# A change to a kernel

A Trainium2 kernel in raw Bass. Each change is traced through the code before it is run; then its result is given, and at the end why.

## The inputs

From the reference program:

~~~python
D_MODEL = 1024
BATCH = 1
SEQ = 256
DEPTH = 2
POOL_WINDOWS = (2, 4, 8, 16)
POOL_GROUP = 128
POOL_WIDTH = POOL_GROUP * len(POOL_WINDOWS)
ATTN_HEADS = 8
HEAD_DIM = 64
ATTN_WIDTH = ATTN_HEADS * HEAD_DIM
MOBA_BLOCK = 256
MOBA_TOPK = 3
Q_CHUNK = 64
RNN_BLOCKS = 10
RNN_BLOCK = 128
RNN_WIDTH = RNN_BLOCKS * RNN_BLOCK
RNN_CONV = 4
RG_C = 8.0
D_FF = 2816
FFN_CONV = 3
EPS = 1e-6
NEG_INF = -1e30
N_EVEN = (DEPTH + 1) // 2
N_ODD = DEPTH // 2
PLE_DIM = 256
Q_BLOCK = 128
MLA_HEADS = 8
MLA_Q_RANK = 256
MLA_KV_RANK = 128
MLA_NOPE = 64
MLA_ROPE = 32
MLA_V = 64
ROPE_THETA = 10000.0
DIFF_HEADS = 4
DIFF_QK = 64
DIFF_V = 128
WIN_HEADS = 8
WIN_KV_HEADS = 2
WIN_GROUP = WIN_HEADS // WIN_KV_HEADS
WIN_HEAD_DIM = 64
WINDOW = 128
N_ALIBI = DIFF_HEADS + WIN_HEADS
N_BRANCH = 3
BRANCH_WIDTH = 512
CONV_WIDTH = 3
IN_COLS = sum(IN_SPLITS)
_drawn_inputs = setup_inputs
def setup_inputs(seed=0):
    out = dict(first_inputs(seed))
    for name, value in second_inputs(seed + 1).items():
        if name != "x":
            out[name + "_2"] = value
    return out
def setup_inputs(seed=0):
    import zlib
    import numpy as np
    out = dict(_drawn_inputs(seed))
    spreads = {}
    factors = {'pa_q_gain': 4.505,
     'pa_k_gain': 4.939,
     'rg_b_a': 8.0,
     'rg_b_x': 8.0,
     'ffn_conv_b': 3.988,
     'g_q_lora_2': 8.0,
     'g_kv_lora_2': 8.0,
     'g_mla_q_2': 8.0,
     'g_mla_k_2': 8.0,
     'g_diff_q_2': 3.311,
     'g_diff_k_2': 3.445,
     'lam_q1_2': 9.197,
     'lam_q2_2': 8.0,
     'lam_k2_2': 5.05,
     'g_diff_out_2': 3.131,
     'g_win_q_2': 8.0,
     'g_win_k_2': 8.0,
     'conv_b_2': 5.702,
     'g_ple_2': 2.692,
     'g_ple_in_2': 7.198}
    for name, (base, spread) in spreads.items():
        noise = np.random.default_rng([zlib.crc32(name.encode()), seed]).standard_normal(out[name].shape)
        drawn = base * np.exp(spread * noise) if base else spread * noise
        out[name] = jnp.asarray(drawn.astype(out[name].dtype))
    for name, factor in factors.items():
        out[name] = (out[name] * factor).astype(out[name].dtype)
    return out
~~~

## The kernel

This version passes the check below. Parts that the changes do not touch are left out, as marked.

~~~python
from contextlib import ExitStack
import concourse.bass as bass
from concourse import mybir
ALU = mybir.AluOpType
ACT = mybir.ActivationFunctionType
AX = mybir.AxisListType
F32 = mybir.dt.float32
F32R = mybir.dt.float32r
I32 = mybir.dt.int32
P = 128
S = 256
D = 1024
# ... lines 13 to 36 left out
def kind(stage):
    return stage.rstrip("01") if stage != "pa" else "pa"
# ... lines 39 to 59 left out
def build(nc, W, XT, CON, CON0, VEC, PW, RW, PE_T, POSR, POSC, LAM, OUT, stages=STAGES):
# ... lines 61 to 64 left out
    with ExitStack() as ctx:
# ... lines 66 to 69 left out
        bank = [ctx.enter_context(nc.psum_tensor(f"bank{i}", [P, 512], F32)) for i in range(8)]
        raw = sb("raw", [P, NRAW, UW])
        w_hi = sb("w_hi", [P, NW, UW], F32R)
        esink = sb("esink", [P, 8, 2])
# ... lines 74 to 82 left out
        h_hi = sb("h_hi", [P, DT, S], F32R)
# ... lines 84 to 91 left out
        lg = sb("lg", [P, 2, 512])
        pt = sb("pt", [P, 2, 512])
        ot = sb("ot", [P, 2, 512])
# ... lines 95 to 98 left out
        sums = sb("sums", [P, 24, 2])
        nsink = small[:, 1:9]
        rec = sb("rec", [P, 4, 2])
# ... lines 102 to 126 left out
        names = """con_in gain_in vec_in pos_in pa_in pool_in rg_in pe_in out_done
            setup geo_trig geo_ready lam_exp rgc_act rgc_ready
            pick_in spread_in mask_in picked hi_done lo_done w_used
            x_up sq_ready sq_sum st_done rms_done rinv_done hhi_done h_ready scaled
# ... lines 131 to 137 stand in the diff
            emb_ev est_sum est_done erms pehi pe_ready
            first_hi first_lo second_hi second_lo
            act_chain dve_chain pool_chain""".split()
        sems = {n: sem(n) for n in names}
# ... lines 142 to 146 left out
        class Chain:
# ... lines 148 to 155 left out
            def leave(self, count):
                assert self.n - self.n0 == self.k, (self.n - self.n0, self.k)
                self.n = self.n0 + self.k * count
                self.i = None
        used = [s for s in STAGES if s in stages]
        first = base[used[0]]
        B = {s: base[s] - first for s in used}
        N_UNITS = min(base[used[-1]] + UNITS[kind(used[-1])] - first + 3, n_units - first)
        NORM = {s: i for i, s in enumerate(used)}
        hys = [s for s in used if kind(s) == "hy"]
# ... lines 166 to 199 left out
        def acc_ready(eng, s, j, b):
            if b < 3:
                eng.wait_ge(sems["acc_done"], 3 * gemms.index((s, j)) + b + 1)
            else:
                eng.wait_ge(sems["w_used"], B[s] + LAST[kind(s)][j] + 1)
        def acc_free(eng, s, j, b):
            i = gemms.index((s, j))
            if i:
# ... lines 208 to 212 left out
                elif kind(ps) == "hy" and pj < 3:
                    eng.wait_ge(sems["br_up"], 12 * hys.index(ps) + 4 * pj + b + 1)
                elif kind(ps) == "ple":
                    eng.wait_ge(sems["ple_ev"], 4 * ples.index(ps) + b + 1)
# ... lines 217 to 224 stand in the diff
                if a == s:
                    break
                n += PLAN[kind(a)][what]
            return n
# ... lines 229 to 238 left out
        def group_ready(eng, s, e):
            ub = B[s]
            if kind(s) == "pa" or e <= 6:
                eng.wait_ge(sems["w_used"], ub + e + 1)
            elif e in (7, 8, 10, 11, 12):
                eng.wait_ge(sems["grp_done"], total(s, "parts") + {7: 1, 8: 2, 10: 3, 11: 4, 12: 5}[e])
            else:
                eng.wait_ge(sems["w_used"], ub + {9: 7, 13: 8, 14: 9, 15: 10, 16: 11, 17: 12}.get(e, e - 5) + 1)
# ... lines 247 to 249 left out
        def att_maps(s):
            out = []
            if kind(s) == "pa":
                for h in range(8):
                    p = 64 * (h % 2)
                    out.append(dict(q=[(h // 2, p, 64)], k=[(4 + h // 2, p, 64)], dist="causal", slope=2.0 ** -(h + 1),
                                    v=("pa", h), g=h // 4, slot=h % 4, w=64, sink=None, col=h))
                return out
            al = [2.0 ** (-8.0 * (i + 1) / 12) for i in range(12)]
            for h, m in ((0, 0), (1, 0), (0, 1), (1, 1), (2, 0), (3, 0), (2, 1), (3, 1)):
# ... lines 260 to 266 stand in the diff
            for h in range(8):
                p, r = 64 * (h % 2), 32 * (h % 4)
                out.append(dict(q=[(13 + h // 2, p, 64), (17 + h // 4, r, 32)],
                                k=[(19 + h // 2, p, 64), (23 + h // 4, r, 32)], dist=None, slope=None,
                                v=("mla", h), g=6 + h // 4, slot=h % 4, w=64, sink=None, col=16 + h))
            return out
        def value(v, kt):
            which, h = v
            o, w = {"pa": ((h // 4) * 512 + kt * 256 + (h % 4) * 64, 64),
                    "diff": ((h // 2) * 512 + kt * 256 + (h % 2) * 128, 128),
                    "mla": (1024 + kt * 512 + h * 64, 64), "win": (2048 + kt * 128 + h * 64, 64)}[which]
            return val[:, o:o + w]
        def ended(s, i):
            ms = att_maps(s)
# ... lines 281 to 298 stand in the diff
            return pair(hf, p) if p < 4 else pair(qk, p - 4)
        cq = ot[:].rearrange("p a (b n) -> p (a b) n", b=2)
        block = ctx.enter_context(nc.Block())
        @block.sync
        def _(sp):
# ... lines 304 to 317 left out
            for n in range(NRAW, N_UNITS):
                sp.wait_ge(sems["lo_done"], n - NRAW + 1)
                sp.dma_start(raw[:, n % NRAW], W[stored(n)]).then_inc(raw_in[n % NRAW], 16)
                if n == NRAW:
                    for g in range(4):
                        rows = slice(32 * g, 32 * g + 32)
                        sp.dma_start(con[rows, at:at + 2 * P], CON[0:32, of:of + 2 * P]).then_inc(sems["spread_in"], 16)
                        for odd in range(2):
                            src = CON[0:32, rof:rof + P] if g % 2 == odd else CON[32:64, rof:rof + P]
                            sp.dma_start(con[rows, rat + odd * P:rat + odd * P + P], src).then_inc(sems["spread_in"], 16)
# ... lines 328 to 331 left out
                elif n == NRAW + 2:
                    sp.dma_start(posr, POSR.broadcast_to([P, S])).then_inc(sems["pos_in"], 16)
                    sp.dma_start(posc, POSC).then_inc(sems["pos_in"], 16)
                    sp.dma_start(lamv, LAM.broadcast_to([P, 8 * 64])).then_inc(sems["pos_in"], 16)
# ... lines 336 to 343 left out
        def _(act):
            state = {"split": 2}
            link = Chain(act, "act_chain")
            def split(n0, i=None):
                act.wait_ge(raw_in[n0 % NRAW], plus(16 * (n0 // NRAW + 1), i, 32))
                if n0 >= NW:
                    act.wait_ge(sems["w_used"], plus(n0 - NW + 1, i, 6))
                nc.scalar.activation(w_hi[:, n0 % NW], raw[:, n0 % NRAW], ACT.Copy).then_inc(sems["hi_done"], 1)
# ... lines 352 to 369 left out
            def norm(s, between=None):
# ... lines 371 to 376 left out
                else:
                    nc.scalar.activation(odr[:, 0, 0:1], eps, ACT.Copy)
                    act.wait_ge(first_in, 16)
                    nc.scalar.activation(w_hi[:, 0, 0:UW // 2], raw[:, 0, 0:UW // 2], ACT.Copy).then_inc(sems["first_hi"], 1)
# ... lines 381 to 404 left out
            def ffn(s):
# ... lines 406 to 408 left out
                T = qk[:, 0:4, :]
# ... lines 410 to 415 left out
                def step(s0, i=None):
# ... lines 417 to 424 left out
                    act.wait_ge(sems["scaled"], plus(c0 + 2 * s0 + 1, i, 4))
# ... lines 426 to 433 left out
                    if causal:
                        act.wait_ge(sems["scaled"], plus(c0 + 2 * s0 + 2, i, 4))
# ... lines 436 to 448 left out
                    if s0 and s0 != FF_STEPS - 2:
                        act.wait_ge(sems["w_used"], plus(u + 3, i, 6))
                    nc.scalar.activation(pair(y_hi[:, y_slot(s0)], 0), pair(qk, 3), ACT.Copy).then_inc(sems["yhi"], 1)
# ... lines 452 to 472 left out
            def evacuate(s, e, dst, square=None, src=slice(0, 512)):
# ... lines 474 to 476 left out
                else:
                    act.wait_ge(sems["scaled"], c)
# ... lines 479 to 485 left out
                last.then_inc(sems["in_ev"], 1)
# ... lines 487 to 499 left out
            def set_root(s, j, dim, count):
                act.wait_ge(sems["hst_mm"], total(s, "pairs") + count)
# ... lines 502 to 504 left out
            def turn(s, u):
                n = use_no(s, u)
                act.wait_ge(sems["pt_done"], n + 1)
# ... lines 508 to 518 stand in the diff
                for qt in range(2):
                    p = lg[:, i % 2, qt * S:(qt + 1) * S]
                    if m["dist"]:
                        src, sc = p, -1.0
                    else:
                        src, sc = bank[4 + i % 2][:, qt * S:(qt + 1) * S], 1.0
                    if m["sink"] is not None:
                        h = m["sink"]
                        nc.scalar.activation(esink[:, h, qt:qt + 1], v_(f"sink{s[-1]}", h), ACT.Exp,
                                             bias=nm[:, i, qt:qt + 1])
                    last = nc.scalar.activation(p, src, ACT.Exp, bias=nm[:, i, qt:qt + 1], scale=sc,
                                                accum_out=sums[:, m["col"], qt:qt + 1])
# ... lines 531 to 537 stand in the diff
                nc.scalar.activation(y_hi[:, p % 2].rearrange("p a n -> p (a n)"), ot_tiles(s, p), ACT.Copy)\
                    .then_inc(sems["bhi"], 1)
            def attention(s, fillers):
                n = PLAN[kind(s)]["maps"]
                for i in range(n + 1):
# ... lines 543 to 545 left out
                    early = i % 2 == 1 and i < n and not att_maps(s)[i]["dist"]
# ... lines 547 to 552 left out
                    if i < n and not early and (i or kind(s) == "pa"):
                        softmax(s, i)
                    if kind(s) == "hy" and i == 9:
                        act.wait_ge(sems["od_ss"], hys.index(s) + 1)
# ... lines 557 to 565 stand in the diff
                    if i - 1 in held:
                        after(fillers[i - 1])
            def to_h(s, src, j):
                nc.scalar.activation(pair(h_hi, j), pair(src, j), ACT.Copy).then_inc(sems["h2hi"], 1)
            def pa(s):
# ... lines 571 to 579 left out
                after(ub + 3)
                set_root(s, 1, 64, 4)
# ... lines 582 to 587 stand in the diff
                    for t in range(2):
                        last = nc.scalar.activation(hf[:, 2 * j + t], bank[4 + j][:, t * S:(t + 1) * S], ACT.Copy,
                                                    scale=v_("pool_scale", 2 * j + t))
# ... lines 591 to 598 stand in the diff
            def rg_constants():
                link(nc.scalar.activation(rgt[:, 0], lamr, ACT.Abs))
# ... lines 601 to 603 left out
            def rg(s):
# ... lines 605 to 607 left out
                def scaled(u):
                    act.wait_ge(sems["scaled"], c0 + RG_SCALED.index(u) + 1)
# ... lines 610 to 624 left out
                for k in range(RG_STEPS):
                    hb = lambda t, c: rgh[:, 16 * k + 8 * t + c:16 * k + 8 * t + c + 1]
                    col = lambda v, t: v[:, 2 * k + t:2 * k + t + 1]
# ... lines 628 to 663 left out
            def hy(s):
# ... lines 665 to 680 left out
                nc.scalar.activation(y_hi[:, 1, 0], ot[:, 1, 0:S], ACT.Copy).then_inc(sems["chi"], 1)
# ... lines 682 to 700 left out
                act.wait_ge(sems["scaled"], scale_no(s, 15))
# ... lines 702 to 704 left out
                nc.scalar.activation(sqs(12)[:, 0:S], b[:, 0:S], ACT.Square).then_inc(sems["in_ev"], 1)
                set_root(s, 2, 64, 13)
                after(ub + 11)
                token_values(s, 16, 0).then_inc(sems["in_ev"], 1)
                softmax(s, 0)
                token_values(s, 17, 512).then_inc(sems["in_ev"], 1)
                after(ub + 12)
                attention(s, {2 * j + 1: ub + 13 + j for j in range(12)})
                act.dma_start(val[:, 0:512], PE_T[int(c)]).then_inc(sems["pe_in"], 16)
                act.wait_ge(sems["in_ev"], total(s, "groups") + 30)
                for b in range(3):
                    g = wide[:, 8 * b:8 * b + 8].rearrange("p a n -> p (a n)")
                    nc.scalar.activation(g, g, ACT.Sigmoid).then_inc(sems["sig_done"], 1)
# ... lines 718 to 724 stand in the diff
                for j in range(4):
                    act.wait_ge(sems["mg_up"], 4 * L + j + 1)
# ... lines 727 to 729 left out
                nc.scalar.activation(y_hi[:, 1].rearrange("p a n -> p (a n)"), val[:, 0:512], ACT.Copy).then_inc(sems["pehi"], 1)
                for n in range(31, 34):
                    after(ub + n)
            def ple(s):
# ... lines 734 to 737 left out
                for b in range(4):
                    act.wait_ge(sems["scaled"], scaled_before(s) + b + 1)
                    nc.scalar.activation(pair(wide, 8 + b), bank[b][:], ACT.Sigmoid).then_inc(sems["ple_ev"], 1)
                    if i < len(used):
                        if b == 1:
                            after(ub + 2)
                        elif b == 2:
                            act.wait_ge(sems["w_used"], ub + 4)
# ... lines 746 to 771 left out
        def _(dve):
# ... lines 773 to 833 left out
                    .then_inc(sems["scaled"], 1)
# ... lines 835 to 840 left out
                V.tensor_tensor(dst, z, rinv.unsqueeze(1).broadcast_to([P, 2, S]), ALU.mult).then_inc(sems["in_ev"], 1)
# ... lines 842 to 846 left out
                last.then_inc(sems["in_ev"], 1)
# ... lines 848 to 858 left out
            def ffn(s):
# ... lines 860 to 862 left out
                T = qk[:, 0:4, :]
                def conv(t, tap, sh, s0, i):
# ... lines 865 to 868 left out
                    dst = T[:, t, max(sh, 0):S + min(sh, 0)]
                    src = z[:, a + max(-sh, 0):a + S - max(sh, 0)]
# ... lines 871 to 876 left out
                    dve.wait_ge(sems["w_used"], plus(u + 1, i, 6))
# ... lines 878 to 889 left out
                    dve.wait_ge(sems["w_used"], plus(u + 2, i, 6))
# ... lines 891 to 905 left out
                        dve.wait_ge(sems["scaled"], plus(scaled_before(s) + 2 * s0 + 2, i, 4))
# ... lines 907 to 937 left out
            def geometry(part):
                A, K = geo[:, 2], geo[:, 3]
                if part == 0:
# ... lines 941 to 950 left out
                    V.tensor_reduce(lamt[:, 0:4], lamp, AX.X, ALU.add).then_inc(sems["lam_exp"], 1)
# ... lines 952 to 961 left out
            def cosines():
                dve.wait_ge(sems["geo_trig"], 2)
                link(V.tensor_tensor(half_sin, half_sin, half_sin, ALU.mult))
                V.tensor_scalar(geo[:, 2], half_sin, -2.0, 1.0, ALU.mult, ALU.add).then_inc(sems["geo_ready"], 1)
# ... lines 966 to 971 left out
            def set_scale(s, j):
                dve.wait_ge(sems["hroot"], total(s, "sets") + j + 1)
                V.reciprocal(hr[j], hr[j]).then_inc(sems["hr_ready"], 1)
            def head_norm(s, k, tiles, gains):
# ... lines 976 to 980 left out
                last.then_inc(sems["qk_done"], 1)
            def logits(s, i):
                m, n = att_maps(s)[i], total(s, "maps") + i
                dve.wait_ge(sems["s_done"], n + 1)
                src = bank[4 + i % 2]
                if m["dist"]:
                    if i >= 2:
                        dve.wait_ge(sems["pt_done"], use_no(s, ("map", i - 2)) + 1)
# ... lines 989 to 992 left out
                    red = V.tensor_reduce(nm[:, i], lg[:, i % 2].rearrange("p (a n) -> p a n", a=2), AX.X, ALU.min)
                    if m["sink"] is not None:
                        link(red)
                        red = V.tensor_scalar(nm[:, i], nm[:, i], nsink[:, m["sink"]:m["sink"] + 1], None, ALU.min)
# ... lines 997 to 1024 stand in the diff
                    last = V.tensor_scalar(dtmp[:, q], O[:, q * S + 128:q * S + 256], rec[:, 1, q:q + 1], None, ALU.mult)
                link(last)
                od = ot[:, h // 2].rearrange("p (q h d) -> p q h d", q=2, h=2)[:, :, h % 2]
                for q in range(2):
                    last = V.scalar_tensor_tensor(out=od[:, q], in0=O[:, q * S:q * S + 128], scalar=rec[:, 0, q:q + 1],
                                                  in1=dtmp[:, q], op0=ALU.mult, op1=ALU.subtract)
                last.then_inc(sems["od_free"], 1)
                dve.wait_ge(sems["od_free"], 4 * L + h + 1)
                for q in range(2):
                    link(V.tensor_tensor(dtmp[:, q], od[:, q], od[:, q], ALU.mult))
                last = V.tensor_reduce(odss[:, h], dtmp, AX.X, ALU.add)
                if h == 3:
                    last.then_inc(sems["od_ss"], 1)
            def low_heads(s, n, j):
                dve.wait_ge(sems["h2hi"], 4 * atts.index(s) + n + 1)
                V.tensor_tensor(pair(h_lo, j), pair(hf, j), pair(h_hi, j).bitcast(F32), ALU.subtract)\
                    .then_inc(sems["h2_ready"], 1)
            def attention(s, fillers):
# ... lines 1043 to 1048 stand in the diff
                    head_norm(s, 11, (10, 11), (gw(2), gw(3)))
                    head_norm(s, 12, (12,), (gw(4),))
                    after(B[s] + 12)
                else:
                    pg = lambda t: v_("pa_gain", t)
                    head_norm(s, 2, (2, 3), (pg(2), pg(3)))
# ... lines 1055 to 1060 stand in the diff
                        values(s, fillers[i][1], 512)
                    elif i in fillers:
                        evacuate(s, *fillers[i][1:])
                    if kind(s) == "pa" and i == 5:
# ... lines 1065 to 1070 stand in the diff
                        link(V.reciprocal(odr[:], odr[:]))
                        link(V.tensor_scalar(odr[:], odr[:], 1.0 - LAM0[int(s[-1])], None, ALU.mult))
                        for p in range(2):
                            for q in range(2):
                                o = ot[:, p].rearrange("p (q h d) -> p q h d", q=2, h=2)[:, q]
                                last = V.tensor_tensor(o, o, odr[:, 2 * p:2 * p + 2, q].unsqueeze(2)
# ... lines 1077 to 1083 stand in the diff
            def pa(s):
                ub = B[s]
# ... lines 1086 to 1126 left out
            def rg(s):
                norm(s)
                at = lambda u: B[s] + RG_ORDER.index(u)
                def gate(k):
                    dve.wait_ge(sems["w_used"], at(f"g{k}") + 1)
                    g = qk[:, 2:4] if k % 2 == 0 else qk[:, 22:24]
                    V.tensor_tensor(g, bank[4][:].rearrange("p (a n) -> p a n", a=2),
                                    rinv.unsqueeze(1).broadcast_to([P, 2, S]), ALU.mult).then_inc(sems["scaled"], 1)
                def branch(k):
                    dve.wait_ge(sems["w_used"], at(f"x{k}") + 1)
                    scale(bank[5])
                def conv(k):
                    dve.wait_ge(sems["rtx"], k + 1)
                    for sh in (1, 2, 3):
                        for t in range(2):
                            dst = qk[:, t, sh:S]
# ... lines 1143 to 1148 left out
                def gates(k):
# ... lines 1150 to 1156 left out
                    V.scalar_tensor_tensor(out=pair(qk, 6), in0=pair(qk, 6), scalar=1.0, in1=pair(qk, 4),
                                           op0=ALU.add, op1=ALU.mult).then_inc(sems["rm"], 1)
# ... lines 1159 to 1176 left out
                        dve.wait_ge(sems["w_used"], at(f"o{k - 2}") + 1)
# ... lines 1178 to 1213 left out
            def rotate(dst, n, src_bank, rope):
                dve.wait_ge(sems["rope_mm"], rope + 1)
                tmp = lg[:, 0, 0:n * S].rearrange("p (a n) -> p a n", a=n)
                src = src_bank[:, 0:n * S].rearrange("p (a n) -> p a n", a=n)
# ... lines 1218 to 1223 left out
                dve.wait_ge(sems["h2hi"], 4 * atts.index(s) + j + 1)
                V.tensor_tensor(pair(h_lo, j), pair(sq, j), pair(h_hi, j).bitcast(F32), ALU.subtract)\
                    .then_inc(sems["h2_ready"], 1)
            def hy(s):
# ... lines 1228 to 1273 left out
                    .then_inc(sems["qk_done"], 1)
# ... lines 1275 to 1346 left out
                    pool.wait_ge(sems["h2hi"], 4 * a + j + 1)
# ... lines 1348 to 1351 left out
                    pool.wait_ge(sems["in_ev"], total(s, "groups") + 6 + 2 * half)
# ... lines 1353 to 1396 left out
        def _(pe):
            T = nc.tensor
# ... lines 1399 to 1427 left out
                m.then_inc(sems["w_used"], 1)
# ... lines 1429 to 1439 left out
                        m.then_inc(sems["w_used"], 1)
# ... lines 1441 to 1447 left out
                m.then_inc(sems["w_used"], 1)
# ... lines 1449 to 1472 left out
                    last.then_inc(sems["w_used"], 1)
# ... lines 1474 to 1485 left out
                        last.then_inc(sems["w_used"], 1)
# ... lines 1487 to 1506 left out
                        column_tile(u, 1, ba[:, S:2 * S]).then_inc(sems["w_used"], 1)
# ... lines 1508 to 1520 left out
                    column_tile(u + 1, 1, bb[:, S:2 * S]).then_inc(sems["w_used"], 1)
# ... lines 1522 to 1537 left out
            def embedding_sum(s):
                pe.wait_ge(sems["est_sum"], ples_of(s) + 1)
                T.matmul(bank[3][:, 0:S], ones, wide[:, 8], start=True, stop=True).then_inc(sems["est_done"], 1)
            def group_bank(s, e):
                g = total(s, "groups") + e
                if e >= 4:
                    pe.wait_ge(sems["in_ev"], g - 3 if e < group_turns(s) or e < 6 else g - 1)
                return group_of(s, e)
            def feature_unit(s, n, e, between=None):
# ... lines 1547 to 1551 left out
                column_tile(n, 1, b[:, S:2 * S]).then_inc(sems["w_used"], 1)
            def token_unit(s, n, e):
# ... lines 1554 to 1556 left out
                token_tile(n, 1, 0, 256, b[:, S:2 * S]).then_inc(sems["w_used"], 1)
            def set_stat(s, half, k, pairs, group, before=None):
                if group is not None:
                    pe.wait_ge(sems["in_ev"], total(s, "groups") + group + 1)
# ... lines 1561 to 1568 left out
                m.then_inc(sems["hst_mm"], len(pairs))
# ... lines 1570 to 1574 left out
            def broadcast(s, j, k, pairs):
                q = total(s, "pairs") + k
                pe.wait_ge(sems["hr_ready"], total(s, "sets") + j + 1)
                if kind(s) == "hy" and k >= 10:
                    pe.wait_ge(sems["qk_done"], q)
                    pe.wait_ge(sems["rope_done"], hys.index(s) + 1)
                elif q + len(pairs) > 4:
                    pe.wait_ge(sems["qk_done"], q + len(pairs) - 4)
# ... lines 1583 to 1592 left out
            def broadcast_ropes(s, j, k, half):
                q = total(s, "pairs") + k
                pe.wait_ge(sems["hr_ready"], total(s, "sets") + j + 1)
                pe.wait_ge(sems["qk_done"], q - 3)
# ... lines 1597 to 1601 left out
            def scores(s, i):
                ms = att_maps(s)
                for j in (i - 2, i - 1):
                    if j >= 0:
                        pe.wait_ge(sems["lp_done" if ms[j]["dist"] else "exp_done"], total(s, "maps") + j + 1)
                if kind(s) == "pa" and i == 4:
                    pe.wait_ge(sems["qk_done"], total(s, "pairs") + 4)
                n = len(ms[i]["q"])
                for qt in range(2):
                    for a in range(n):
                        for m, b in ((ms[i], bank[4]), (ms[i + 1], bank[5])):
# ... lines 1613 to 1615 left out
                            if qt and a == n - 1:
                                last.then_inc(sems["s_done"], 1)
            def transposed(s, u):
                n = use_no(s, u)
                if n >= 2:
# ... lines 1621 to 1627 stand in the diff
                    src = ot[:, u[1] % 2]
                for qt in range(2):
                    for kt in range(2):
                        m = T.transpose(b[:, kt * S + qt * P:kt * S + qt * P + P], src[:, qt * S + kt * P:qt * S + kt * P + P],
                                        c_("ident"))
# ... lines 1633 to 1652 stand in the diff
                        last = T.matmul(o, pt[:, i % 2, kt * S + qt * P:kt * S + qt * P + P], value(m["v"], kt),
# ... lines 1654 to 1659 stand in the diff
                    scores(s, 0)
                for i in range(n + 1):
                    if i % 2 and i + 1 < n:
# ... lines 1663 to 1672 stand in the diff
                        for u in uses(s, i):
                            if kind(s) == "hy" or u[0] == "map":
                                transposed(s, u)
            def half_units(s, n0, e0, count):
                def fill(i):
# ... lines 1678 to 1684 left out
                    if i % 2:
                        m.then_inc(sems["w_used"], 1)
                return fill
            def pa(s):
# ... lines 1689 to 1703 left out
                token_tile(ub + 4, 1, 0, 256, b[:, S:2 * S]).then_inc(sems["w_used"], 1)
                pe.wait_ge(sems["qk_done"], p0 + 2)
                def fill(i):
                    if i == 1:
                        pe.wait_ge(sems["in_ev"], g0 + 5)
                    if i < 6:
# ... lines 1710 to 1715 left out
                        if i % 2:
                            m.then_inc(sems["w_used"], 1)
                    if i == 0:
                        broadcast(s, 1, 2, [(2, 2), (6, 2)])
                    if i == 6:
                        pe.wait_ge(sems["in_ev"], g0 + 8)
                        pe.wait_ge(sems["h2_ready"], 4 * atts.index(s) + 1)
                        onto(s, 0, ub + 8, h_parts(2), True, False, part=range(4))
                    if i == 7:
                        pe.wait_ge(sems["o_ev"], total(s, "opairs") + 1)
                        onto(s, 0, ub + 8, h_parts(2), True, False, part=(4, 5))
                attention(s, fill)
                pe.wait_ge(sems["lp_done"], total(s, "maps") + 8)
                pe.wait_ge(sems["pool_p"], 1)
                pe.wait_ge(sems["pool_in"], 16)
                for g in range(4):
                    m = T.matmul(bank[4 + g // 2][:, (g % 2) * S:(g % 2 + 1) * S],
                                 wide[:, 13:15].rearrange("p a n -> p (a n)")[:, g * P:(g + 1) * P], pool_u[:, g, 8:8 + S],
                                 start=True, stop=True)
                    if g % 2:
# ... lines 1736 to 1742 stand in the diff
            def rg(s):
                rw = wide[:, 0:10].rearrange("p a n -> p (a n)")
                c0 = scaled_before(s)
                at = lambda u: B[s] + RG_ORDER.index(u)
                def columns(u, b):
                    unit(at(u))
                    column_tile(at(u), 0, bank[b][:, 0:S])
                    column_tile(at(u), 1, bank[b][:, S:2 * S]).then_inc(sems["w_used"], 1)
                def gate(k):
# ... lines 1752 to 1754 left out
                    pe.wait_ge(sems["scaled"], c0 + RG_SCALED.index(f"g{k - 1}") + 1)
                    columns(f"g{k}", 4)
                def branch(k):
                    if k:
                        pe.wait_ge(sems["xcv"], k)
                    if k == 0:
# ... lines 1761 to 1763 left out
                        column_tile(at("x0"), 1, bank[5][:, S:2 * S]).then_inc(sems["w_used"], 1)
# ... lines 1765 to 1799 left out
            def hy(s):
# ... lines 1801 to 1808 left out
                def latent_sums():
                    pe.wait_ge(sems["in_ev"], g0 + 2)
# ... lines 1811 to 1813 left out
                    T.matmul(bank[6][:, S:2 * S], ones, sq[:, 6], start=True, stop=True).then_inc(sems["cst_done"], 1)
# ... lines 1815 to 1818 left out
                T.matmul(bank[7][:, 0:S], c_("perm"), crs[:, 2], start=True, stop=True).then_inc(sems["rope_mm"], 1)
                def latent_group(e):
# ... lines 1821 to 1829 left out
                    m.then_inc(sems["w_used" if e == 9 else "grp_done"], 1)
                def latent_values(kt):
# ... lines 1832 to 1834 left out
                    m.then_inc(sems["grp_done" if kt == 0 else "w_used"], 1)
# ... lines 1836 to 1858 left out
                token_tile(ub + 10, 1, 128, 128, b[:, S + 128:2 * S]).then_inc(sems["w_used"], 1)
                broadcast(s, 1, 8, [(6, 2)])
                broadcast_ropes(s, 1, 9, 1)
                pe.wait_ge(sems["qk_done"], hp + 5)
# ... lines 1863 to 1869 left out
                token_tile(ub + 11, 1, 0, 256, b[:, S:2 * S]).then_inc(sems["w_used"], 1)
# ... lines 1871 to 1875 left out
                token_tile(ub + 12, 1, 0, 256, b[:, S:2 * S]).then_inc(sems["w_used"], 1)
                attention(s, half_units(s, ub + 13, 18, 12))
                for b in range(3):
                    for j in range(2):
                        p = 2 * b + j
                        pe.wait_ge(sems["b_ready"], 6 * L + p + 1)
# ... lines 1882 to 1891 stand in the diff
                    pe.wait_ge(sems["h2_ready"], 4 * atts.index(s) + j + 1)
                    onto(s, 3, ub + 31 + j, h_parts(j), j == 0, j == 3)
            def ple(s):
                ub = B[s]
# ... lines 1896 to 2072 left out
~~~

## The check

Each version is built for the chip and then run in the instruction-level simulator with its race detector on. The run must end, and the outputs must be finite and agree with the reference within bounds. A version can fail by a data race, a semaphore race, a deadlock, NaN or inf, wrong values, a read of memory that it has not written, or a refusal by the build. The simulator fills memory that was never written with NaN and refuses most reads of bytes that still belong to an earlier tile. The race detector takes semaphore waits and drains, with what follows from them, as order. Queue order serves between TensorE's matmuls and transposes, except in the row-tile case below; on another engine it does not order a compute instruction's write after an earlier compute instruction's read, whatever the distance. It also counts as data races, when nothing orders them, two engines on one PSUM bank and 32-partition quadrant, reads included; two matmuls from different row tiles of one tiling mode into one bank and quadrant; and two Pool instructions in which different Q7 cores both read or both write the same 16 partitions, the cores being counted from each operand's start partition. A wait on an engine's compute instruction covers its earlier compute instructions. Most reads of SBUF or PSUM bytes last written under another tensor's name are refused, padding included.

## Change 1, to the kernel above

~~~diff
--- before.py
+++ after.py
@@ -131,7 +131,7 @@
             acc_done br_up mg_up ple_ev h2hi h2_ready
             grp_done in_ev hst_mm krsq hroot hr_ready bc_done qk_done
             cst_done crms cf_done chi c_ready rope_mm rope_done kro_done
-            s_done lp_done exp_done pt_done pt_ev pv_done o_ev od_free od_ss od_root
+            s_done lp_done exp_done norm_done pt_done pt_ev pv_done o_ev od_free od_ss od_root
             pool_p pm_done psc sig_done bhi b_ready
             tu tg cvu cvg gelu ymul yhi ffy
             rgelu rexp rgin rtx xcv rmm rsig rth rm rsb rgy ryhi ry_ready
@@ -217,8 +217,8 @@
                 else:
                     eng.wait_ge(sems["x_up"], 4 * NORM[ps] + b + 1)
         PLAN = {
-            "pa": dict(groups=8, parts=0, pairs=4, sets=2, maps=8, ogroups=2, opairs=2),
-            "hy": dict(groups=30, parts=5, pairs=13, sets=3, maps=24, ogroups=8, opairs=6)}
+            "pa": dict(groups=8, parts=0, pairs=4, sets=2, maps=8, ogroups=2, opairs=2, turned=0, scaled=8),
+            "hy": dict(groups=30, parts=5, pairs=13, sets=3, maps=24, ogroups=8, opairs=6, turned=2, scaled=16)}
         def total(s, what):
             n = 0
             for a in atts:
@@ -260,7 +260,7 @@
                 t, p = 2 * m + h // 2, 64 * (h % 2)
                 out.append(dict(q=[(t, p, 64)], k=[(4 + t, p, 64)], dist="plain", slope=al[8 + h],
                                 v=("diff", h), g=h, slot=m, w=128, sink=None, col=2 * h + m))
-            for h in (0, 4, 1, 5, 2, 6, 3, 7):
+            for h in (0, 5, 1, 4, 2, 7, 3, 6):
                 p = 64 * (h // 4)
                 out.append(dict(q=[(8 + h % 4, p, 64)], k=[(12, p, 64)], dist="win", slope=al[h],
                                 v=("win", h // 4), g=4 + h // 4, slot=h % 4, w=64, sink=h, col=8 + h))
@@ -281,18 +281,21 @@
             if i < 0 or i >= len(ms):
                 return None
             return ms[i]["g"] if all(m["g"] != ms[i]["g"] for m in ms[i + 1:]) else None
-        TURNS = {"pa": {5: [0], 8: [1]}, "hy": {12: [0], 13: [1], 16: [2], 17: [3], 21: [4], 24: [5]}}
+        TURNS = {"pa": {}, "hy": {12: [0], 13: [1]}}
         def uses(s, i):
             n = PLAN[kind(s)]["maps"]
             both = ([("map", i)] if i < n else []) + [("pair", p) for p in TURNS[kind(s)].get(i, [])]
             return both[::-1] if kind(s) == "pa" else both
         def use_no(s, what):
-            n = total(s, "maps") + total(s, "opairs")
+            n = total(s, "maps") + total(s, "turned")
             for i in range(PLAN[kind(s)]["maps"] + 1):
                 for u in uses(s, i):
                     if u == what:
                         return n
                     n += 1
+        def normed_no(s, i):
+            if att_maps(s)[i]["w"] == 64:
+                return total(s, "scaled") + sum(m["w"] == 64 for m in att_maps(s)[:i]) + 1
         def ot_tiles(s, p):
             if kind(s) == "pa":
                 return pair(hf, 2 + p)
@@ -508,11 +511,14 @@
                 src = bank[6 + n % 2][:]
                 if u[0] == "map":
                     nc.scalar.activation(pt[:, u[1] % 2], src, ACT.Copy).then_inc(sems["pt_ev"], 1)
-                elif kind(s) == "hy" and u[1] < 2:
+                else:
                     nc.scalar.activation(ot_tiles(s, u[1]), src, ACT.Copy, scale=v_(f"g_dout{s[-1]}"))\
                         .then_inc(sems["pt_ev"], 1)
-                else:
-                    nc.scalar.activation(ot_tiles(s, u[1]), src, ACT.Copy).then_inc(sems["pt_ev"], 1)
+            def leave(s, g):
+                gg = total(s, "ogroups") + g
+                act.wait_ge(sems["pv_done"], gg + 1)
+                nc.scalar.activation(ot_tiles(s, g if kind(s) == "pa" else g - 2), bank[2 + gg % 2][:], ACT.Copy)\
+                    .then_inc(sems["o_ev"], 1)
             def softmax(s, i):
                 m, n = att_maps(s)[i], total(s, "maps") + i
                 act.wait_ge(sems["lp_done"], n + 1)
@@ -531,7 +537,10 @@
                 last.then_inc(sems["exp_done"], 1)
             def branch_input(s, p):
                 ub = B[s]
-                act.wait_ge(sems["pt_ev"], use_no(s, ("pair", p)) + 1)
+                if p < 2:
+                    act.wait_ge(sems["pt_ev"], use_no(s, ("pair", p)) + 1)
+                else:
+                    act.wait_ge(sems["o_ev"], total(s, "opairs") + p + 1)
                 if p >= 2:
                     act.wait_ge(sems["w_used"], ub + 25 + p - 1)
                     after(ub + 25 + p - 2)
@@ -557,9 +566,12 @@
                         nc.scalar.activation(odr[:], odss[:], ACT.Sqrt, bias=eps, scale=1.0 / 128)\
                             .then_inc(sems["od_root"], 1)
                     if kind(s) == "pa" and i == 5:
-                        turn(s, ("pair", 0))
-                        act.wait_ge(sems["pt_ev"], use_no(s, ("pair", 0)) + 1)
+                        leave(s, 0)
+                        act.wait_ge(sems["o_ev"], total(s, "opairs") + 1)
                         to_h(s, hf, 2)
+                    if kind(s) == "hy" and i in (17, 21):
+                        for g in {17: (4, 5), 21: (6,)}[i]:
+                            leave(s, g)
                     held = (9, n - 1) if kind(s) == "hy" else (5,)
                     if i in fillers and i not in held:
                         after(fillers[i])
@@ -582,6 +594,7 @@
                 token_values(s, 4, 0).then_inc(sems["in_ev"], 1)
                 after(ub + 4)
                 attention(s, {1: ub + 5, 3: ub + 6, 5: ub + 7})
+                leave(s, 1)
                 act.wait_ge(sems["vec_in"], 16)
                 for j in range(2):
                     act.wait_ge(sems["pm_done"], j + 1)
@@ -591,8 +604,7 @@
                     last.then_inc(sems["psc"], 1)
                     act.wait_ge(sems["psc"], j + 1)
                     to_h(s, hf, j)
-                turn(s, ("pair", 1))
-                act.wait_ge(sems["pt_ev"], use_no(s, ("pair", 1)) + 1)
+                act.wait_ge(sems["o_ev"], total(s, "opairs") + 2)
                 to_h(s, hf, 3)
                 for n in range(8, 11):
                     after(ub + n)
@@ -718,7 +730,7 @@
                     if b < 2:
                         branch_input(s, b + 2)
                     if b == 0:
-                        turn(s, ("pair", 5))
+                        leave(s, 7)
                 branch_input(s, 4)
                 branch_input(s, 5)
                 after(ub + 29)
@@ -997,28 +1009,24 @@
                 else:
                     red = V.tensor_reduce(nm[:, i], src[:].rearrange("p (a n) -> p a n", a=2), AX.X, ALU.max, negate=True)
                 red.then_inc(sems["lp_done"], 1)
+            def divide(s, i):
+                m, a = att_maps(s)[i], 2 + i % 2
+                dve.wait_ge(sems["exp_done"], total(s, "maps") + i + 1)
+                z = sums[:, m["col"]]
+                if m["sink"] is not None:
+                    link(V.tensor_tensor(z, z, esink[:, m["sink"]], ALU.add))
+                link(V.reciprocal(rec[:, a], z))
+                for qt in range(2):
+                    p = lg[:, i % 2, qt * S:(qt + 1) * S]
+                    last = V.tensor_scalar(p, p, rec[:, a, qt:qt + 1], None, ALU.mult)
+                last.then_inc(sems["norm_done"], 1)
             def outputs(s, g):
-                K, ms = kind(s), att_maps(s)
+                ms = att_maps(s)
                 mine = sorted((m for m in ms if m["g"] == g), key=lambda m: m["col"])
                 a, n, gg = mine[0]["col"], len(mine), total(s, "ogroups") + g
                 dve.wait_ge(sems["pv_done"], gg + 1)
-                if mine[0]["sink"] is not None:
-                    h = mine[0]["sink"]
-                    link(V.tensor_tensor(sums[:, a:a + n], sums[:, a:a + n], esink[:, h:h + n], ALU.add))
                 link(V.reciprocal(rec[:, 0:n], sums[:, a:a + n]))
                 O = bank[2 + gg % 2]
-                pairs = total(s, "opairs")
-                if K == "pa" or g >= 4:
-                    p = g if K == "pa" else g - 2
-                    if p >= 2:
-                        dve.wait_ge(sems["pt_done"], use_no(s, ("pair", p - 2)) + 1)
-                    src = O[:].rearrange("p (q h d) -> p q h d", q=2, h=4)
-                    dst = ot[:, p % 2].rearrange("p (q h d) -> p q h d", q=2, h=4)
-                    for q in range(2):
-                        last = V.tensor_tensor(dst[:, q], src[:, q], rec[:, 0:4, q].unsqueeze(2).broadcast_to([P, 4, 64]),
-                                               ALU.mult)
-                    last.then_inc(sems["o_ev"], 1)
-                    return
                 h, L = g, hys.index(s)
                 link(V.tensor_scalar(rec[:, 1], rec[:, 1], lamt[:, 8 + int(s[-1]):9 + int(s[-1])], None, ALU.mult))
                 for q in range(2):
@@ -1043,6 +1051,8 @@
                 n = PLAN[kind(s)]["maps"]
                 logits(s, 0)
                 logits(s, 1)
+                if kind(s) == "pa":
+                    divide(s, 0)
                 if kind(s) == "hy":
                     gw = lambda t: v_(f"g_win{s[-1]}", t)
                     head_norm(s, 10, (8, 9), (gw(0), gw(1)))
@@ -1055,6 +1065,8 @@
                     head_norm(s, 3, (6, 7), (pg(6), pg(7)))
                     after(B[s] + 4)
                 for i in range(1, n, 2):
+                    if att_maps(s)[i]["w"] == 64 and att_maps(s)[i]["dist"]:
+                        divide(s, i)
                     if i + 1 < n:
                         logits(s, i + 1)
                     if i in fillers and fillers[i][2] is None:
@@ -1065,6 +1077,10 @@
                         low_heads(s, 0, 2)
                     if i + 2 < n:
                         logits(s, i + 2)
+                        if att_maps(s)[i + 1]["w"] == 64:
+                            divide(s, i + 1)
+                            if not att_maps(s)[i + 2]["dist"]:
+                                divide(s, i + 2)
                     if kind(s) == "hy" and i == 11:
                         L = hys.index(s)
                         dve.wait_ge(sems["od_root"], L + 1)
@@ -1077,7 +1093,7 @@
                                                        .broadcast_to([P, 2, 128]), ALU.mult)
                             last.then_inc(sems["o_ev"], 1)
                     for e in (i - 1, i):
-                        if ended(s, e) is not None:
+                        if ended(s, e) is not None and att_maps(s)[e]["w"] == 128:
                             outputs(s, ended(s, e))
                     if i in fillers:
                         after(fillers[i][0])
@@ -1621,7 +1637,10 @@
                     pe.wait_ge(sems["pt_ev"], n - 1)
                 b = bank[6 + n % 2]
                 if u[0] == "map":
-                    pe.wait_ge(sems["exp_done"], total(s, "maps") + u[1] + 1)
+                    if att_maps(s)[u[1]]["w"] == 64:
+                        pe.wait_ge(sems["norm_done"], normed_no(s, u[1]))
+                    else:
+                        pe.wait_ge(sems["exp_done"], total(s, "maps") + u[1] + 1)
                     src = lg[:, u[1] % 2]
                 else:
                     pe.wait_ge(sems["o_ev"], total(s, "opairs") + u[1] + 1)
@@ -1633,20 +1652,11 @@
                 m.then_inc(sems["pt_done"], 1)
             def outputs(s, i):
                 m = att_maps(s)[i]
-                g = total(s, "ogroups") + m["g"]
-                if kind(s) == "pa" and i == 0:
-                    pe.wait_ge(sems["qk_done"], total(s, "pairs") + 4)
-                if kind(s) == "pa" and i == 4:
-                    pe.wait_ge(sems["in_ev"], total(s, "groups") + 7)
-                if kind(s) == "hy" and i == 0:
+                output_bank(s, i)
+                if i == 0:
                     pe.wait_ge(sems["in_ev"], total(s, "groups") + 18)
-                if m["slot"] == 0 and m["g"] >= 2:
-                    if kind(s) == "hy" and m["g"] - 2 < 4:
-                        pe.wait_ge(sems["od_free"], 4 * hys.index(s) + m["g"] - 1)
-                    else:
-                        pe.wait_ge(sems["o_ev"], total(s, "opairs") + m["g"] - 2 - 2 + 1)
                 pe.wait_ge(sems["pt_ev"], use_no(s, ("map", i)) + 1)
-                b = bank[2 + g % 2]
+                b = bank[2 + (total(s, "ogroups") + m["g"]) % 2]
                 for qt in range(2):
                     o = b[:, qt * S + m["slot"] * m["w"]:qt * S + (m["slot"] + 1) * m["w"]]
                     for kt in range(2):
@@ -1654,6 +1664,30 @@
                                         start=kt == 0, stop=kt == 1)
                 if ended(s, i) is not None:
                     last.then_inc(sems["pv_done"], 1)
+            def output_bank(s, i):
+                m = att_maps(s)[i]
+                if m["g"] >= 2 and all(e["g"] != m["g"] for e in att_maps(s)[:i]):
+                    if m["g"] - 2 < 4:
+                        pe.wait_ge(sems["od_free"], 4 * hys.index(s) + m["g"] - 1)
+                    else:
+                        pe.wait_ge(sems["o_ev"], total(s, "opairs") + m["g"] - 2 - 2 + 1)
+            def output_pair(s, i):
+                if kind(s) == "pa" and i == 0:
+                    pe.wait_ge(sems["qk_done"], total(s, "pairs") + 4)
+                if kind(s) == "pa" and i == 4:
+                    pe.wait_ge(sems["in_ev"], total(s, "groups") + 7)
+                output_bank(s, i)
+                output_bank(s, i + 1)
+                pe.wait_ge(sems["pt_ev"], use_no(s, ("map", i + 1)) + 1)
+                for kt in range(2):
+                    for e in (i, i + 1):
+                        m = att_maps(s)[e]
+                        a, r = m["slot"] // 2, 64 * (m["slot"] % 2)
+                        last = T.matmul(bank[2 + (total(s, "ogroups") + m["g"]) % 2][r:r + 64, a * S:(a + 1) * S],
+                                        value(m["v"], kt), pt[:, e % 2, kt * S:(kt + 1) * S],
+                                        start=kt == 0, stop=kt == 1, skip_group_check=True)
+                        if kt and ended(s, e) is not None:
+                            last.then_inc(sems["pv_done"], 1)
             def attention(s, fill):
                 n = PLAN[kind(s)]["maps"]
                 if kind(s) == "pa":
@@ -1663,10 +1697,10 @@
                         scores(s, i + 1)
                     if i < n:
                         fill(i)
-                    if kind(s) == "pa" and i == 5:
-                        transposed(s, ("pair", 0))
-                    if i and (kind(s) == "pa" or i < n):
+                    if i and att_maps(s)[i - 1]["w"] == 128:
                         outputs(s, i - 1)
+                    elif i and i % 2 == 0 and (kind(s) == "pa" or i < n):
+                        output_pair(s, i - 2)
                     if kind(s) == "hy" and i == 0:
                         pe.wait_ge(sems["qk_done"], total(s, "pairs") + 13)
                     if i < n:
@@ -1736,7 +1770,6 @@
                         m.then_inc(sems["pm_done"], 1)
                 pe.wait_ge(sems["o_ev"], total(s, "opairs") + 2)
                 onto(s, 0, ub + 8, h_parts(2), True, False, part=(6, 7))
-                transposed(s, ("pair", 1))
                 for n, j in enumerate((0, 1, 3)):
                     pe.wait_ge(sems["h2_ready"], 4 * atts.index(s) + n + 2)
                     onto(s, 0, ub + 9 + n, h_parts(j), False, n == 2)
@@ -1882,10 +1915,9 @@
                         if p == 0:
                             pe.wait_ge(sems["in_ev"], g0 + 30)
                             onto(s, b, ub + 25, y_parts(0), True, False, between={
-                                2: lambda: outputs(s, 23),
+                                2: lambda: output_pair(s, 22),
                                 4: lambda: pe.wait_ge(sems["o_ev"], total(s, "opairs") + 5),
                                 6: lambda: pe.wait_ge(sems["o_ev"], total(s, "opairs") + 6)})
-                            transposed(s, ("pair", 5))
                         else:
                             onto(s, b, ub + 25 + p, y_parts(p % 2), j == 0, j == 1)
                 for j in range(4):
~~~

### Trace

1. Hunks in diff order.
 - Names: semaphore `norm_done` is added.
 - `PLAN`: `turned` (0, 2) and `scaled` (8, 16) are added.
 - Window head order becomes (0,5,1,4,2,7,3,6).
 - `TURNS`: only hy pairs 0 and 1 are still transposed. `normed_no` counts width-64 maps.
 - ACT `turn`: the plain pair copy goes. `leave` copies `bank[2 + gg % 2]` to `ot_tiles` and increments `o_ev`.
 - `branch_input`, ACT `attention`, `pa` and the hy tail: `turn(pair)` is replaced by `leave`, and waits on `pt_ev` by waits on `o_ev`.
 - DVE: `divide` scales `lg` in place using `rec[:, 2:4]`. `outputs` is left only for width 128.
 - PE: `transposed` waits on `norm_done`. `output_pair` writes [64 features, 256 queries] into partitions r:r+64. The pa pair transposes and `transposed(s, ("pair", 5))` are dropped.

2. Counts. hy has 8 window and 8 MLA maps, so `scaled` is 16; pa has 8. hy keeps pairs at 12 and 13, so `turned` is 2. `normed_no` for hy map 8 is base+1 and for map 23 is base+16. `divide` runs 8; 9; 10; ...; 15; 16, 17; ...; 22, 23. At i=13, `divide(14)` runs and map 15 has a `dist`, so it follows at i=15. Each map is divided once, in order.

3. Are the operands of `output_pair` legal, and is the layout right? lhsT is `value` [128 keys, 64] and rhs is `pt[:, e % 2, kt*S:(kt+1)*S]` [128 keys, 256 queries], since the transposes put key tile kt in columns kt*256. The output starts at partition 0 or 64. For pa map 2, a=1 and r=0; for map 3, a=1 and r=64. That is the feature-tile layout the old transpose gave.

4. Can one head's `start` clear another's partial sum? pa pair (0,1) shares bank 2 but on quadrants 0-1 and 2-3. Window pair (0,5) is bank 2 rows 0-63 and bank 3 rows 64-127; (1,4) is the reverse. The zero region is bank × written quadrants, as the Trainium skill's PSUM page says, and clearing bits keeps finished data. The interleaved kt order is therefore sound.

5. `pt` slots. PE loop 2 runs `output_pair(0)` before `transposed(map 2)`. `turn(map 2)` writes `pt[:, 0]` after that `pt_done`, which covers the earlier reads. Map 3 writes `pt[:, 1]`, whose reader map 1 finished in the same pair. Waiting for `pt_ev` of map i+1 covers map i. At the last pa trip, i=8, `output_pair(6)` is issued; hy's `output_pair(22)` sits in the tail.

6. `divide` hazards. `exp_done` covers `lg`, `sums` and `esink`; `link` orders the sum and the reciprocal. Is `rec[:, 2]` rewritten by map i+2 while map i still reads it? With a `dist`, `logits(i+2)` waits for `pt_done` of map i, and PE waited for `norm_done` there. Without one, the needed `exp_done(i+2)` depends on the ACT turns, whose exact lines are left out. `outputs` uses `rec[:, 0:2]` only, so there is no overlap there.

7. Does `divide` close a cycle? For pa, `scores(0)` raises `s_done` to 2, then logits 0 and 1, `softmax(0)`, `divide(0)`. PE needs `head_norm` 3 only at `output_pair(0)` in loop 2. `divide(1)` precedes `logits(2)`, whose scores are issued in PE loop 1 after `transposed(map 0)`. In the middle, `divide(17)` needs the early `softmax(17)`, fed by `scores(16)` in PE loop 15. No cycle appears in the printed lines.

8. `o_ev` now has two incrementing engines. In hy, DVE gives +1 and +2; PE's pair transposes in loops 12 and 13 wait for both, and `leave(4)` waits for a `pv_done` from PE loop 16. The increments are ordered. Group 6 starts in PE loop 18 after `o_ev` +3 from ACT loop 17; group 7 starts in loop 22 after +4.

9. The removed blocks took waits with them. In pa, ACT at i == 5 had `turn(s, ("pair", 0))`, a wait on `pt_done` of a transpose that PE issued after `fill(5)`. It therefore covered every matmul of `fill(0)` to `fill(5)`, that is, units ub+5 to ub+7. Now `leave(s, 0)` waits for `pv_done` of group 0, which ends at map 3: `output_pair(2)` in PE loop 4, after `fill(4)` but before `fill(5)`.

10. What does ACT write next? `to_h(s, hf, 2)` writes `pair(h_hi, 2)`, tiles 4 and 5. What does `fill(5)` read? It is the second half of unit ub+7 (`if i % 2: m.then_inc(w_used)`). Its matmul lines are left out, but an input projection over all 1024 features takes `h_hi`, the only high-part buffer with `DT` tiles. So tiles 4 and 5 are read.

11. Does another wait order ACT after `fill(5)`? `softmax(5)` needs `lp_done` 6, from `scores(4)` in PE loop 3. `after(ub+7)`, the natural `w_used` wait, is in `held` and runs in loop 6. The `o_ev` wait is met by ACT's own `leave`. A turn of map 5 before it would suffice, but the old numbering put pair 0 before map 5 and the old pair turn stood at this point, so map 5 is turned in loop 6; loop 5 turns map 4, transposed before `fill(5)`. The hidden turn lines are read through that numbering.

12. Does DVE protect it? At i=5 DVE's evacuation waits for unit ub+7 before `low_heads(s, 0, 2)`. This guards `h_lo`, but `low_heads` itself waits for `h2hi`, so it follows the ACT write and cannot guard `h_hi`.

13. Elsewhere: pa's `leave(s, 1)` reads bank 3 before PE's `onto(... part=(6, 7))`, which waits for `o_ev` +2. hy's `leave` writes come from ordered banks and do not touch `h_hi`.

14. Weighing: head order, column tiles, `pt` reuse and counters hold in the printed lines. The likely first fault is in the first pa stage: ACT's write of `h_hi` tiles 4-5 has no order after PE's reads in `fill(5)`. The detector should report a data race whatever the timing. The remaining doubt is the left-out lines of ACT's attention loop and of `fill`.

Verdict before the run: it fails with a data race (chance of passing: 22 in 100).

### Result

The version failed with a data race.

~~~text
RaceCondition: Single-core race (core 0)
WRITE(h_hi) without proper synchronization with prior op READ(h_hi) which is PE instruction #438, but this WRITE is only synchronized with PE instructions through #419.
Prior Instruction I-6413 :  PE Matmult out=[dt.float32@bank1_set+256:[[512, 128], [1, 256]]] in=[dt.float32r@h_hi_set+1024:[[2048, 128], [1, 256]], dt.float32r@w_lo_set+3200:[[6144, 128], [1, 128]]] start_tensor_calc=False stop_tensor_calc=False tile_size=(128, 128) tile_position=(0, 0) 
Current Instruction I-669 : ACT Activation wait:S[o_ev]>=1 out=[dt.float32r@h_hi_set+1024:[[2048, 128], [1, 512]]] in=[dt.float32@hf_set+1024:[[2048, 128], [1, 512]], 0, 1, 0] func=ActivationFunctionType.Copy  update:S[h2hi]++1
~~~

## Trying a fix

Steps 9 to 11 found it: I-669 is `to_h(s, hf, 2)`, and PE #438 lies past #419, likely in `fill(5)`. ACT needs `w_used` through unit ub+7. Same move: `branch_input(s, 2)` waits for ub+26, but unit ub+25 awaits `o_ev` +6 from the later `leave(s, 7)`.

~~~diff
--- before.py
+++ after.py
@@ -569,4 +569,5 @@
                         leave(s, 0)
                         act.wait_ge(sems["o_ev"], total(s, "opairs") + 1)
+                        act.wait_ge(sems["w_used"], B[s] + 8)
                         to_h(s, hf, 2)
                     if kind(s) == "hy" and i in (17, 21):
@@ -728,8 +729,8 @@
                     g = wide[:, 8 * b:8 * b + 8].rearrange("p a n -> p (a n)")
                     nc.scalar.activation(g, g, ACT.Sigmoid).then_inc(sems["sig_done"], 1)
+                    if b == 0:
+                        leave(s, 7)
                     if b < 2:
                         branch_input(s, b + 2)
-                    if b == 0:
-                        leave(s, 7)
                 branch_input(s, 4)
                 branch_input(s, 5)
~~~

The count B[s] + 8 is reached when `fill(5)` ends unit ub+7, which needs nothing ACT does after this point, and the next unit needs `h2_ready`. Moving `leave(s, 7)` first breaks the tail cycle: `output_pair(s, 22)` raises `pv_done` before PE asks for `o_ev` +6. The remaining risk is a fault in left-out lines of the hy stages, which the first stop hid. Chance of passing: 77 in 100.

The patched version passed the check.

The run confirms that the two hunks together pass; neither ran alone, so the tail cycle was never seen, and the patched version was not run on a chip. The wait cures the race. It gives up the overlap of `to_h(s, hf, 2)` with `fill(5)`, which the old pair turn did not have either. "needs nothing ACT does after this point" and the order inside `onto` rest on left-out lines.

## Why change 1 failed

The rule is the checker's, that semaphore waits make order. Before the change, `turn(s, ("pair", 0))` protected this `to_h`, through a transpose issued after `fill(5)`. The Trainium skill's architecture page says engines run in parallel and synchronize only through semaphores, so a chip could overwrite an operand still being read (not run). For the tail: an increment that a unit needs must not stand behind a wait for that unit's end.

The trace in hindsight. The forecast was right, and steps 9 to 11 decided it. The result settles the doubt about tile 4 of `h_hi`. Step 10 (which buffer `fill(5)` reads) and step 11 (which map is turned at that trip) rested on left-out lines. Step 7's closing claim, "No cycle appears in the printed lines", looked only at `divide` and missed the hy tail, likely a cycle, as `onto`'s body is left out. Step 13 passed over it; the patched version does not have it, and no run showed it.

To carry over. When a semaphore wait is removed, as when an evacuation moves to another engine or a transpose is dropped, list what that wait also covered, such as reads of a buffer overwritten next. Check also that the new producer does not stand behind a wait on the unit that consumes it.
